# A change to a kernel

A Trainium2 kernel in raw Bass. Each change is traced through the code before it is run; then its result is given, and at the end why.

## The inputs

From the reference program:

~~~python
D_MODEL = 1024
BATCH = 1
SEQ = 256
DEPTH = 2
D_MIX = D_MODEL
HG_HEADS = 4
HG_DK = 128
HG_DV = 128
HG_W = HG_HEADS * HG_DV
HG_CHUNK = 64
NSA_HEADS = 8
NSA_KV_HEADS = 2
NSA_DH = 64
NSA_G = NSA_HEADS // NSA_KV_HEADS
NSA_W = NSA_HEADS * NSA_DH
KV_W = NSA_KV_HEADS * NSA_DH
CMP_BLOCK = 32
CMP_STRIDE = 16
CMP_HIDDEN = 128
SLC_BLOCK = 64
SLC_TOPK = 16
SLC_Q_BLOCK = 64
WINDOW = 512
Q_BLOCK = 128
FORCE_SCORE = 1e4
ROPE_THETA = 500000.0
ROPE_DIM = NSA_DH // 4
PLE_DIM = 256
RMS_EPS = 1e-6
IN_SPLITS = (HG_W,) * 5 + (NSA_W,) + (KV_W,) * 6 + (3 * NSA_HEADS, NSA_W)
IN_COLS = 5 * HG_W + NSA_W + 6 * KV_W + 3 * NSA_HEADS + NSA_W
N_EVEN = (DEPTH + 1) // 2
N_ODD = DEPTH // 2
LRU_WIDTH = D_MODEL // 2
LRU_HEADS = 8
LRU_HEAD_DIM = LRU_WIDTH // LRU_HEADS
LRU_CONV = 4
LRU_C = 8.0
LRU_MIN_RAD = 0.9
LRU_MAX_RAD = 0.999
SC_WIDTH = D_MODEL // 2
SC_CONV = 3
EVEN_IN = 2 * LRU_WIDTH + 3 * SC_WIDTH
SGU_WIDTH = D_MODEL // 2
SGU_HEADS = 8
CHUNK = 128
FOX_HEADS = 8
def setup_inputs(seed=0):
    out = dict(first_inputs(seed))
    for name, value in second_inputs(seed + 1).items():
        if name != "x":
            out[name + "_2"] = value
    return out
def setup_inputs(seed=0):
    import zlib
    import numpy as np
    out = dict(_drawn_inputs(seed))
    spreads = {}
    factors = {'hgrn_onorm_g': 4.602,
     'nsa_qnorm_g': 8.0,
     'nsa_knorm_g': 8.0,
     'cmp_pe': 4.902,
     'ple_norm_g': 5.378,
     'lru_ba_2': 8.0,
     'lru_bx_2': 5.257,
     'sgu_norm_2': 5.59,
     'fox_bf_2': 4.945,
     'sgu_b_2': 2.892}
    for name, (base, spread) in spreads.items():
        noise = np.random.default_rng([zlib.crc32(name.encode()), seed]).standard_normal(out[name].shape)
        drawn = base * np.exp(spread * noise) if base else spread * noise
        out[name] = __import__('jax').numpy.asarray(drawn.astype(out[name].dtype))
    for name, factor in factors.items():
        out[name] = (out[name] * factor).astype(out[name].dtype)
    return out
~~~

## The kernel

This version passes the check below. Parts that the changes do not touch are left out, as marked.

~~~python
from contextlib import ExitStack
import numpy as np
import concourse.bass as bass
from concourse import mybir
P = 128
T = 256
NT = T // P
D = 1024
ND = D // P
DEPTH = 2
HALF = 512
NH4 = HALF // P
# ... lines 13 to 21 left out
SLOTS = 3
PANEL = 2048
# ... lines 24 to 61 left out
    at = 0
# ... lines 63 to 117 left out
    def put(key, src, c0, n, split=True):
# ... lines 119 to 134 left out
LOADS, LOAD_NO, SPLIT_NO = panel_plan()
LANDED = []
# ... lines 137 to 140 left out
def build(nc, a, out):
    fills = {}
    bank_fills = [0] * 8
    with ExitStack() as ctx:
        def sb(name, cols, dt=F32):
            return ctx.enter_context(nc.sbuf_tensor(name, [P, cols], dt))
        sems = {}
        def sem(name):
            if name not in sems:
                sems[name] = ctx.enter_context(nc.semaphore(name))
            return sems[name]
        PS = ctx.enter_context(nc.psum_tensor("ps", [P, 4096], F32))
        ps = [PS[:, 512 * b:512 * (b + 1)] for b in range(8)]
        psum_full = [sem(f"psum_full{b}") for b in range(8)]
        psum_free = [sem(f"psum_free{b}") for b in range(8)]
        panel_landed = [sem(f"panel_landed{s}") for s in range(SLOTS)]
# ... lines 157 to 161 left out
        def v3(t, n, off=0):
            w = t.shape[1] - off
            return t[:, off:off + w].rearrange("p (n w) -> p n w", n=n)
        H = sb("residual", ND * T)
        XH, XL = sb("input_high", ND * T, F32R), sb("input_low", ND * T, F32R)
        SQ = sb("squares", ND * T)
        RAW = sb("panels", SLOTS * PANEL)
        HI, LO = sb("panels_high", SLOTS * PANEL, F32R), sb("panels_low", SLOTS * PANEL, F32R)
        Y = UW = XF = SQ
# ... lines 171 to 184 left out
        AD = sb("decay_diag", 1024)
# ... lines 186 to 203 left out
        SC = sb("cmp_scores", 256)
        SS = sb("small", 256)
        PCT = sb("cmp_probs_t", 256)
        VCB = sb("cmp_values", 512)
        HID = sb("cmp_hidden", 64)
        HIDV = sb("cmp_hidden_rep", P)
        KC = sb("cmp_k", 64)
        KCZ = sb("cmp_k_padded", 64)
# ... lines 212 to 217 stand in the diff
        raw, high_slots, low_slots = ([t[:, s * PANEL:(s + 1) * PANEL] for s in range(SLOTS)] for t in (RAW, HI, LO))
        def const(name):
            at, n = CONST_COLS[name]
            return CN[:, at:at + n]
        def vec(name, n=0, m=1):
            at = VEC_AT[name] + n
            return VC[:, at:at + m]
        h3, xf3, sq3, xh3, xl3 = (v3(t, ND) for t in (H, XF, SQ, XH, XL))
        ident = const("ident")
# ... lines 227 to 229 left out
        ad = AD[:, :].rearrange("p (h n t) -> p h n t", h=4, n=NT)
        ac = v3(AC, 4)
        vh = v3(VH, NT)
# ... lines 233 to 239 left out
        at = 0
# ... lines 241 to 248 left out
        vrows = v3(QN, 8)
        FINAL, OUT, TS = UK[:, :], KZ, SS[:, 0:8]
        def panel_size(n):
            name, l, *r = LOADS[n][0]
            return {"vv0": NKH * VV, "vv1": NKH * VV, "ff": ND * 8}.get(name, PANEL)
# ... lines 254 to 256 left out
        def free(name):
            return psum_free[fills[name][0]]
# ... lines 259 to 261 left out
        def bank(name):
            return ps[fills[name][0]]
# ... lines 264 to 286 left out
        sq_ready, sq_folded = sem("squares_ready"), sem("squares_folded")
# ... lines 288 to 305 left out
        kc_ready = sem("cmp_k_ready")
        cmp_shift_ready, cmp_exp_ready, cp_ready = (sem("cmp_shifted_ready"), sem("cmp_exp_ready"),
                                                    sem("cmp_probs_ready"))
        nmax_ready = sem("neg_max_ready")
        exps_ready = sem("exps_ready")
        p_ready = sem("probs_ready")
        sig_ready, gate_tanh_ready = sem("gate_sigmoids_ready"), sem("gate_tanh_ready")
# ... lines 313 to 318 stand in the diff
        down_done, half_done = sem("ffn_down_done"), sem("half_by_token_done")
        out_stored = sem("out_stored")
        gain_landed, token_out = sem("final_gain_landed"), sem("out_by_token_ready")
        token_squares, token_squares_added = sem("out_squares_ready"), sem("out_squares_added")
        token_rinv = sem("out_rinv_ready")
        dve_step, act_step = sem("vector_step"), sem("scalar_step")
        BF = sb("forget_bias", 1)
        glu = [v3(t, 4) for t in (SG, HZ)]
        ones, head_ones = const("ones"), const("head_ones")
# ... lines 328 to 331 left out
        unscaled_no = {n: i for i, n in enumerate(gains)}
# ... lines 333 to 336 left out
        ul, uh = ([U[:, (s * ND + c) * T:(s * ND + c + 1) * T] for c in range(ND)] for s in range(2))
        first_up = v3(KQ, 4)
        GH, GL = sb("ffn_hidden_high", 1024, F32R), sb("ffn_hidden_low", 1024, F32R)
        hidden = [v3(VH[:, par * 512:(par + 1) * 512], 2) for par in range(2)]
        gh3, gl3 = ([v3(t[:, par * 512:(par + 1) * 512], 2) for par in range(2)] for t in (GH, GL))
        block = ctx.enter_context(nc.Block())
        @block.tensor
        def _(pe):
# ... lines 345 to 352 left out
            def done(name, ins):
                order_of[name] = len(order_of)
                ins.then_inc(psum_full[fills[name][0]], 1)
                last_done[0] = name
            next_split = [SLOTS]
# ... lines 358 to 360 left out
            def freed(key, when, place):
                panel_free[key] = when
                while next_split[0] < len(SPLIT_KEYS):
                    q = next_split[0]
                    n = LOAD_NO[SPLIT_KEYS[q]]
# ... lines 366 to 372 left out
            def landed(key):
                n = LOAD_NO[key]
                pe.wait_ge(panel_landed[n % SLOTS], LANDED[n])
            def split(key):
                pe.wait_ge(low_ready, SPLIT_NO[key] + 1)
            def raw_panel(key, nk=ND, n=512):
                return raw[LOAD_NO[key] % SLOTS][:, 0:nk * n].rearrange("p (k n) -> p k n", k=nk)
# ... lines 380 to 395 left out
            def small_chunk(dst, w3, col, x3, nk=ND, m=P):
                for k in range(nk):
                    ins = pe.matmul(dst, w3[:, k, col:col + m], x3[:, k, :], start=(k == 0), stop=(k == nk - 1))
                return ins
# ... lines 400 to 414 left out
            def first_two(names, b, keys, nidx, sum_bank=0, sum_at=None):
                x = [(uh[k], ul[k]) if nidx in gains else (xh3[:, k, :], xl3[:, k, :]) for k in range(ND)]
                for i in range(2):
# ... lines 418 to 420 left out
                    for k in range(ND):
# ... lines 422 to 427 left out
                        for j in range(2):
                            ins = product3(ps[b[i]][:, j * T:(j + 1) * T],
                                           [t[:, k, j * P:(j + 1) * P] for t in parts(keys[i])],
                                           x[k], k == 0 and j == 0, True, skip_group_check=True)
                    if names:
                        done(names[i], ins)
# ... lines 434 to 436 left out
            def tokens(names, b, keys, cols=HALF, between=None):
                for n in range(NT):
                    begin(names[n], b + n)
                for h, key in enumerate(keys):
                    split(key)
                    for n in range(NT):
                        ins = by_token(ps[b + n][:, 0:cols], parts(key, NKH, cols), n, h)
                        if h == 1:
                            done(names[n], ins)
# ... lines 446 to 453 left out
            def norm_sum(nidx, b=0, quarters=range(4)):
                for g in quarters:
                    if g == 0:
                        begin(f"ms{nidx}", b)
                    pe.wait_ge(sq_ready, 4 * nidx + g + 1)
                    for c in (2 * g, 2 * g + 1):
                        ins = pe.matmul(ps[b][:, 0:T], ones, sq3[:, c, :], start=(c == 0), stop=(c == ND - 1))
                    if g == 3:
                        done(f"ms{nidx}", ins)
# ... lines 463 to 471 stand in the diff
            pe.wait_ge(const_landed, 16)
            pe.wait_ge(x_landed, 32)
            for g in range(4):
                begin(f"x{g}", g)
                for j in range(4):
                    c, n = 2 * g + j // 2, j % 2
                    ins = pe.transpose(ps[g][:, j * P:(j + 1) * P], xt[:, n, c * P:(c + 1) * P], ident)
                done(f"x{g}", ins)
            def scores(tag, u, q, keys, forget=None):
# ... lines 481 to 483 left out
                for n in range(NT):
                    w, c = (n + 1) * P, n * P
                    for r in range(2):
                        h = slice(64 * r, 64 * r + 64)
                        pe.matmul(ps[b[r]][:, c:c + w], q[h, n * P:(n + 1) * P], keys[h, r, 0:w],
                                  start=(n == 0), stop=True, tile_position=(64 * r, 0), skip_group_check=True)
                for r in range(2):
                    diagonal = ps[b[r]][:, 0:512].rearrange("p (n s) -> p n s", n=2)[:, :, 0:P]
                    ins = pe.matmul(diagonal, IDB[:, :], NGB[:, :].unsqueeze(1).to_broadcast([P, 2, P]),
                                    start=False, stop=True, skip_group_check=True)
                    if forget is None:
                        done(f"{tag}S{r}_{u}", ins)
                if forget is not None:
# ... lines 497 to 503 stand in the diff
                bb = pidx % 2
                pe.wait_ge(p_ready, pidx + 1)
                begin(f"{tag}A{u}", 6)
                for r in range(2):
                    pe.transpose(ps[6][:, r * T:r * T + P], probs[bb][0][:, r, :], ident)
                    ins = pe.transpose(ps[6][:, r * T + P:(r + 1) * T], probs[bb][1][:, r, 0:P], ident)
                done(f"{tag}A{u}", ins)
                begin(f"{tag}B{u}", 7)
                for r in range(2):
                    ins = pe.transpose(ps[7][:, r * P:(r + 1) * P], probs[bb][1][:, r, P:T], ident)
                done(f"{tag}B{u}", ins)
            def values(tag, u, pidx, vals, o, start, close=None):
# ... lines 516 to 518 left out
                for r in range(2):
                    pe.matmul(o[64 * r:64 * r + 64, :], vals(0, r), pt_lo[bb][:, r, :],
                              start=start, stop=True, skip_group_check=True)
                    ins = pe.matmul(o[64 * r:64 * r + 64, P:T], vals(1, r), pt_hi[bb][:, r, :],
                                    start=False, stop=True, skip_group_check=True)
                if close:
                    done(close, ins)
            def output(tag, l):
                for g in range(4):
# ... lines 528 to 530 left out
                    for ks in (range(0, 4), range(4, ND)):
                        for j in range(2):
                            for k in ks:
                                if g == 0:
                                    pe.wait_ge(y_ready, 4 * l + k // 2 + 1)
                                ins = product3(ps[b][:, j * T:(j + 1) * T],
                                               [t[:, k, j * P:(j + 1) * P] for t in parts(key)],
                                               tuple(t[:, k * T:(k + 1) * T] for t in ((GH, GL) if k < 4 else (XH, XL))),
                                               k == 0 and j == 0, True, skip_group_check=True)
                    done(f"{tag}{g}", ins)
# ... lines 541 to 545 left out
            for g in range((NVT + 3) // 4):
                begin(f"vec{g}", 4 + g)
                for j in range(min(4, NVT - 4 * g)):
                    r = min(P, NVEC - (4 * g + j) * P)
                    ins = pe.transpose(ps[4 + g][:, j * P:j * P + r], vrows[0:r, 4 * g + j, :], ident[0:r, 0:r])
# ... lines 551 to 554 left out
            for l in range(DEPTH):
# ... lines 556 to 775 left out
                def output_rows(g, ks):
# ... lines 777 to 780 left out
                    for j in range(2):
                        for k in ks:
                            pe.wait_ge(y_ready, 4 * l + k // 2 + 1)
                            ins = product3(ps[b][:, j * T:(j + 1) * T], [t[:, k, j * P:(j + 1) * P] for t in parts(key)],
                                           (xh3[:, k, :], xl3[:, k, :]), k == 0 and j == 0, True,
                                           skip_group_check=True)
# ... lines 787 to 820 left out
                for g in range(4):
# ... lines 822 to 825 left out
                    for j in range(2):
                        ins = small_chunk(ps[b][:, j * T:(j + 1) * T], raw_panel(("pp", l), 2, 1024),
                                          (2 * g + j) * P, ptr[:, l], nk=2)
                    done(f"pp{g}_{l}", ins)
# ... lines 830 to 835 left out
            for l in range(DEPTH):
                L = DEPTH + l
                todo = noting(L)
                if l == 0:
                    def panels(*names):
                        for name, b in names:
                            for g in range(2):
                                two_chunks(f"{name}{g}", b + g, (f"{name}{g}", L),
                                           normed=nidx if (name, g) == ("ga", 0) else None)
                    first_two(["xa0", "xa1"], (1, 2), [("xa0", L), ("xa1", L)], nidx, 0, (0, 7))
                    panels(("ga", 5))
                    pe.wait_ge(bd_landed, 64)
                    for name, w, b in (("lr", 0, (7, 0)), ("li", 512, (1, 2))):
                        for g in range(2):
# ... lines 850 to 855 left out
                            done(f"{name}{g}", ins)
                    panels(("cp", 3), ("vb", 5), ("bp", 1))
                    normed_last[nidx] = "bp1"
                else:
                    first_two(["fq0", "fq1"], (1, 2), [("fq0", L), ("fq1", L)], nidx, 0, (1, 2))
                    for g in range(2):
# ... lines 862 to 868 stand in the diff
                    pe.wait_ge(sgu_landed, 16)
                    for g in range(2):
                        begin(f"wt{g}", (7, 2)[g])
                        for j in range(4):
                            hd = 4 * g + j
                            ins = pe.transpose(ps[(7, 2)[g]][:, j * P:(j + 1) * P],
                                               PT[:, hd * P:(hd + 1) * P], ident)
                        done(f"wt{g}", ins)
                    todo(("wt",))
                    for g in range(2):
# ... lines 879 to 890 stand in the diff
                        begin(f"sg{g}", b)
                        for j in range(2):
                            for n in range(NT):
                                for r in range(2):
                                    hd = 4 * g + 2 * j + r
                                    s = j * T + n * P
                                    ins = pe.matmul(ps[b][64 * r:64 * r + 64, s:s + P],
                                                    QN[:, n * 512 + hd * 64:n * 512 + (hd + 1) * 64],
                                                    AD[:, hd * P:(hd + 1) * P], start=True, stop=True)
                        done(f"sg{g}", ins)
# ... lines 901 to 913 left out
                    def output_rows(g, ks):
                        key, b = (f"wo{g}", L), out_banks[g]
# ... lines 916 to 918 left out
                        for j in range(2):
                            for k in ks:
                                pe.wait_ge(y_ready, 4 * L + k // 2 + 1)
                                ins = product3(ps[b][:, j * T:(j + 1) * T], [t[:, k, j * P:(j + 1) * P] for t in parts(key)],
                                               (xh3[:, k, :], xl3[:, k, :]), k == 0 and j == 0, True,
                                               skip_group_check=True)
                        if ks[-1] == ND - 1:
                            done(f"wm_{l}_{g}", ins)
# ... lines 927 to 978 left out
                def down_by_token(par, w, close):
                    for n in range(NT):
                        t = slice(n * P, (n + 1) * P)
                        for h in range(2):
                            for k in range(2):
                                ins = product3(ps[4 + 2 * n + h][:, :], (gh3[par][:, k, t], gl3[par][:, k, t]),
                                               [part[:, k, h * 512:(h + 1) * 512] for part in w], False, True,
                                               skip_group_check=True)
# ... lines 987 to 990 left out
                def down(par, i, close=False, first=False):
# ... lines 992 to 1002 left out
                    for g in range(4):
                        if first:
                            begin(f"down{g}_{l}", 4 + g)
                        for j in range(2):
                            c = slice((2 * g + j) * P, (2 * g + j + 1) * P)
                            for k in range(2):
                                ins = product3(ps[4 + g][:, j * T:(j + 1) * T], [w[i][:, k, c] for i in range(2)],
                                               (gh3[par][:, k, :], gl3[par][:, k, :]),
                                               first and j == 0 and k == 0, True,
                                               skip_group_check=True)
# ... lines 1013 to 1046 left out
        def _(act):
            steps = [0]
            def link(ins):
                steps[0] += 1
                ins.then_inc(act_step, 1)
                act.wait_ge(act_step, steps[0])
            def f(dst, src, func, **kw):
                return nc.scalar.activation(dst, src, func, **kw)
            def copy_out(name, dst, src):
                full(act, name)
                nc.scalar.copy(dst, src).then_inc(free(name), 1)
            def high_part(n, slot, size=PANEL, when=None, landed=None):
                if landed is None:
                    landed = LANDED[n]
                act.wait_ge(panel_landed[n % SLOTS], landed)
                if when is not None:
                    act.wait_ge(*when)
                nc.scalar.copy(high_slots[slot][:, 0:size], raw[n % SLOTS][:, 0:size]).then_inc(high_ready, 1)
# ... lines 1065 to 1078 left out
            def input_high(nidx):
                for c in range(ND):
                    act.wait_ge(xf_ready, 8 * nidx + c + 1)
                    nc.scalar.copy(xh3[:, c, :], xf3[:, c, :]).then_inc(xh_ready, 1)
# ... lines 1083 to 1095 left out
            def square(g):
                f(sq3[:, 2 * g:2 * g + 2, :], h3[:, 2 * g:2 * g + 2, :], ACT.Square).then_inc(sq_ready, 1)
            def squares(nidx, ready, between=None, quarters=range(4)):
                if 3 in quarters and (nidx == 0 or nidx not in gains):
                    log_exp()
                for g in quarters:
# ... lines 1102 to 1104 left out
                    f(sq3[:, 2 * g:2 * g + 2, :], h3[:, 2 * g:2 * g + 2, :], ACT.Square).then_inc(sq_ready, 1)
# ... lines 1106 to 1109 left out
            def norm(nidx):
                full(act, f"ms{nidx}")
                f(RINV[:, :], bank(f"ms{nidx}")[:, 0:T], ACT.Ln, bias=EPSC[:, 0:1],
                  scale=1.0 / D).then_inc(free(f"ms{nidx}"), 1)
                drained(act, f"ms{nidx}")
# ... lines 1115 to 1117 left out
            def head_rinv(names, dst, width, n):
                for j, name in enumerate(names):
                    full(act, name)
                    w = n // len(names)
                    f(dst[:, j * w:(j + 1) * w], bank(name)[:, 0:w], ACT.Ln, bias=EPSC[:, 0:1],
                      scale=1.0 / width).then_inc(free(name), 1)
                drained(act, names[-1])
                return f(dst, dst, ACT.Exp, scale=-0.5)
            def exps(tag, u, pidx):
# ... lines 1127 to 1130 left out
                for r in range(2):
# ... lines 1132 to 1136 left out
                    ins.then_inc(free(name), 1)
# ... lines 1138 to 1161 left out
            for l in range(DEPTH):
# ... lines 1163 to 1194 left out
                for place, step, *arg in agenda[l]:
# ... lines 1196 to 1205 left out
                    elif step == "copy":
                        name, dst = f"{arg[0]}_{l}", dest[arg[0]]
                        copy_out(name, dst, bank(name)[:, 0:dst.shape[1]])
                        if arg[0] == "nq1":
                            drained(act, name)
                            f(SQ[:, 0:1024], QN[:, :], ACT.Square).then_inc(qsq_ready, 1)
                    elif step == "blocks":
# ... lines 1213 to 1219 left out
                        ins.then_inc(free(name), 1)
# ... lines 1221 to 1225 left out
                    elif step == "gates":
                        for n in range(NT):
# ... lines 1228 to 1230 left out
                            f(gates[:, n, :], bank(name)[:, 2 * P:VV], ACT.Exp, scale=-1.0).then_inc(free(name), 1)
# ... lines 1232 to 1240 left out
                    elif step == "k_pad":
# ... lines 1242 to 1248 left out
                        ins.then_inc(free(name), 1)
# ... lines 1250 to 1262 left out
                    elif step == "o_square":
# ... lines 1264 to 1266 left out
                        f(SQ[:, 0:1024], QP[:, :], ACT.Square).then_inc(osq_ready, 1)
# ... lines 1268 to 1272 left out
                    elif step == "cmp_softmax":
                        act.wait_ge(cmp_shift_ready, l + 1)
                        f(SC[:, :], SC[:, :], ACT.Exp).then_inc(cmp_exp_ready, 1)
# ... lines 1276 to 1305 left out
                for g in range(4):
# ... lines 1307 to 1309 left out
                    f(Y[:, s], bank(name)[:, :], ACT.Sigmoid).then_inc(free(name), 1)
# ... lines 1311 to 1315 left out
            for l in range(DEPTH):
                if l == 0:
# ... lines 1318 to 1332 left out
                    for g in range(2):
                        full(act, f"ga{g}")
                        f(SG[:, g * 512:(g + 1) * 512], bank(f"ga{g}")[:, :],
                          ACT.Gelu_apprx_tanh).then_inc(free(f"ga{g}"), 1)
                        split_after(f"ga{g}")
                    for name, dst, bias in (("lr", HZ, "lru_ba_2"), ("li", NZ, "lru_bx_2")):
                        for g in range(2):
# ... lines 1340 to 1344 left out
                            ins.then_inc(free(f"{name}{g}"), 1)
# ... lines 1346 to 1374 left out
                else:
# ... lines 1376 to 1387 left out
                    for g in range(2):
# ... lines 1389 to 1391 left out
                        nc.scalar.copy(kz[64:128, g, 1, :, :], src[64:128]).then_inc(free(f"fk{g}"), 1)
# ... lines 1393 to 1397 left out
                    for place, step, *arg in agenda[DEPTH + l]:
# ... lines 1399 to 1402 left out
                        elif step == "zg":
                            for n in range(NT):
                                full(act, f"zg{n}")
                                f(QN[:, n * 512:(n + 1) * 512], bank(f"zg{n}")[:, :],
                                  ACT.Gelu_apprx_tanh).then_inc(free(f"zg{n}"), 1)
# ... lines 1408 to 1421 left out
                        elif step == "zu":
                            g = arg[0]
                            full(act, f"zu{g}")
                            f(SG[:, g * 512:(g + 1) * 512], bank(f"zu{g}")[:, :],
                              ACT.Gelu_apprx_tanh).then_inc(free(f"zu{g}"), 1)
# ... lines 1427 to 1514 left out
        def _(dve):
            steps = [0]
            V = nc.vector
            def step(ins):
                steps[0] += 1
                ins.then_inc(dve_step, 1)
            def settle():
                dve.wait_ge(dve_step, steps[0])
            def link(ins):
                step(ins)
                settle()
            def wide(col, shape):
                return col.to_broadcast(shape)
            def normed(nidx, gain, g0):
# ... lines 1529 to 1531 left out
                def chunk_low(c):
                    dve.wait_ge(xh_ready, 8 * nidx + c + 1)
                    V.tensor_tensor(xl3[:, c, :], xf3[:, c, :], xh3[:, c, :].bitcast(F32),
                                    ALU.subtract).then_inc(xn_ready, 1)
# ... lines 1536 to 1542 left out
            def unscaled_low(nidx, g):
                for c in (2 * g, 2 * g + 1):
                    dve.wait_ge(uh_ready, 8 * unscaled_no[nidx] + c + 1)
                    V.scalar_tensor_tensor(ul[c], h3[:, c, :], vec(gains[nidx][0], gains[nidx][1] + c),
                                           uh[c].bitcast(F32), ALU.mult, ALU.subtract).then_inc(u_ready, 1)
# ... lines 1548 to 1553 left out
            def scale_out(name, dst, factor=None):
                full(dve, name)
                scaled(dst, bank(name)[:, :], factor).then_inc(free(name), 1)
            def mixed_low(m, i):
                s = slice(i * 512, (i + 1) * 512)
                dve.wait_ge(yh_ready, 4 * m + i + 1)
                high, low = (GH, GL) if m == DEPTH and i < 2 else (XH, XL)
                V.tensor_tensor(low[:, s], Y[:, s], high[:, s].bitcast(F32), ALU.subtract).then_inc(y_ready, 1)
            def low_part(n, slot, count, size=PANEL):
                dve.wait_ge(high_ready, count)
                V.tensor_tensor(low_slots[slot][:, 0:size], raw[n % SLOTS][:, 0:size], high_slots[slot][:, 0:size].bitcast(F32),
                                ALU.subtract).then_inc(low_ready, 1)
            next_low = [0]
            def split_low(place, most=len(SPLIT_KEYS)):
                while next_low[0] < most and next_low[0] in high_from and high_from[next_low[0]] <= place:
                    q = next_low[0]
                    n = LOAD_NO[SPLIT_KEYS[q]]
                    low_part(n, q % SLOTS, q + 1, panel_size(n))
# ... lines 1572 to 1584 left out
            def normalise(tag, u, pidx, gate=None):
# ... lines 1586 to 1592 left out
                                         s4.rearrange("p (n r) -> p n r", n=NT), gate, ALU.mult))
                for n in range(NT):
                    w = (n + 1) * P
                    ins = V.tensor_tensor(probs[bb][n], probs[bb][n],
                                          s4[:, 2 * n:2 * n + 2].unsqueeze(2).to_broadcast([P, 2, w]), ALU.mult)
                ins.then_inc(p_ready, 1)
            def fold(nidx, g):
# ... lines 1600 to 1609 stand in the diff
                V.tensor_tensor(H[:, s], H[:, s], bank(name)[:, :], ALU.add).then_inc(free(name), 1)
            def add_odd_output(nidx):
                add_quarter("wm_1_0", 0)
                split_after("wm_1_0")
                unscaled_low(nidx, 0)
                add_quarter("wm_1_1", 1)
                add_quarter("wm_1_2", 2)
# ... lines 1617 to 1651 left out
            for t in (AD, AB, KZ, KCZ):
                V.memset(t[:, :], 0.0)
            step(V.memset(ZR[:, :], 0.0))
# ... lines 1655 to 1657 left out
            for g in range(4):
                full(dve, f"x{g}")
                V.tensor_copy(H[:, g * 512:(g + 1) * 512], bank(f"x{g}")[:, :]).then_inc(free(f"x{g}"), 1)
# ... lines 1661 to 1701 left out
            for l in range(DEPTH):
# ... lines 1703 to 1718 left out
                def level(n, g):
# ... lines 1720 to 1731 left out
                    elif n == NBLK_LVL:
# ... lines 1733 to 1736 left out
                        ins.then_inc(free(name), 1)
# ... lines 1738 to 1763 left out
                for place, kind, *arg in agenda[l]:
# ... lines 1765 to 1809 left out
                    elif kind == "hidden":
# ... lines 1811 to 1813 left out
                        V.tensor_tensor(HID[:, :], bank(f"hid_{l}")[:, 0:64], SS[:, 0:64],
                                        ALU.mult).then_inc(free(f"hid_{l}"), 1)
                        drained(dve, f"hid_{l}")
                        V.tensor_copy(HIDV[:, :].rearrange("p (g r c) -> p g r c", g=2, r=4),
                                      HID[:, 32:64].rearrange("p (g c) -> p g c", g=2).unsqueeze(2)
                                      .to_broadcast([P, 2, 4, 16])).then_inc(hidden_ready, 1)
                    elif kind == "cmp_kv":
                        full(dve, f"vc_{l}")
                        V.tensor_tensor(v3(VCB, 8), const("head16").unsqueeze(2).to_broadcast([P, 8, 64]),
                                        bank(f"vc_{l}")[:, 0:64].unsqueeze(1).to_broadcast([P, 8, 64]),
                                        ALU.mult).then_inc(free(f"vc_{l}"), 1)
# ... lines 1825 to 1837 left out
                    elif kind == "cmp_softmax":
# ... lines 1839 to 1846 left out
                        V.tensor_tensor(s4, by_tile("cmp_neg"),
                                        bank(name)[:, 0:256].rearrange("p (n h c) -> p n h c", n=NT, h=8),
                                        ALU.add).then_inc(free(name), 1)
                        drained(dve, name)
                        link(V.tensor_reduce(r2, s3, AX_X, ALU.max))
                        V.tensor_tensor(s3, s3, r2.unsqueeze(2).to_broadcast([P, 16, 16]),
                                        ALU.subtract).then_inc(cmp_shift_ready, 1)
# ... lines 1854 to 1868 left out
                    elif kind == "on_half":
                        name = f"on0_{l}"
                        full(dve, name)
                        V.scalar_tensor_tensor(Y[:, 1024:1536], bank(name)[:, :], 0.5, NZ[:, 0:512],
                                               ALU.mult, ALU.mult).then_inc(free(name), 1)
# ... lines 1874 to 1890 left out
                    elif kind == "on":
                        name = f"on1_{l}"
                        full(dve, name)
                        V.scalar_tensor_tensor(Y[:, 1536:2048], bank(name)[:, :], 0.5, NZ[:, 512:1024],
                                               ALU.mult, ALU.mult).then_inc(free(name), 1)
# ... lines 1896 to 1910 left out
                for g in range(4):
# ... lines 1912 to 1915 left out
                    V.tensor_tensor(H[:, s], H[:, s], Y[:, s], ALU.add).then_inc(h_ready, 1)
# ... lines 1917 to 1925 left out
            for l in range(DEPTH):
                if l == 0:
# ... lines 1928 to 1956 left out
                    V.scalar_tensor_tensor(QR[:, :], UW[:, 0:1024], 1.0, QR[:, :], ALU.add,
# ... lines 1958 to 1960 left out
                    for c in range(4):
                        s = slice(c * T, (c + 1) * T)
                        step(V.tensor_tensor_scan(UW[:, 1024 + c * T:1024 + (c + 1) * T], QN[:, s], QR[:, s], 0.0,
                                                  ALU.mult, ALU.add))
# ... lines 1965 to 1967 left out
                    settle()
                    for g in range(2):
                        s = slice(g * 512, (g + 1) * 512)
                        V.tensor_tensor(Y[:, s], UW[:, 1024 + g * 512:1024 + (g + 1) * 512], SG[:, s],
# ... lines 1972 to 1975 left out
                    for g in range(2):
                        drained(dve, f"cp{g}")
                        full(dve, f"vb{g}")
                        V.tensor_tensor(QP[:, g * 512:(g + 1) * 512], bank(f"vb{g}")[:, :],
                                        KQ[:, g * 512:(g + 1) * 512], ALU.mult).then_inc(free(f"vb{g}"), 1)
# ... lines 1981 to 1984 left out
                    for g in range(2):
                        dve.wait_ge(conv_ready, 3 + g)
                        step(taps(None, g, lambda j: QP[:, (2 * g + j) * T:(2 * g + j + 1) * T], AD,
                                  "sconv_w_2", 3))
                    settle()
                    for g in range(2):
                        full(dve, f"bp{g}")
                        V.tensor_tensor(Y[:, 1024 + g * 512:1024 + (g + 1) * 512], bank(f"bp{g}")[:, :],
                                        AD[:, g * 512:(g + 1) * 512], ALU.mult).then_inc(free(f"bp{g}"), 1)
# ... lines 1994 to 1996 left out
                        mixed_low(DEPTH, i)
                    split_after("bp1")
                else:
                    split_after("down3_0")
                    normed(nidx, "mix1_norm_2", 0)
                    for name in ("fq0", "fq1", "fk0", "fk1"):
# ... lines 2003 to 2012 stand in the diff
                    link(V.tensor_scalar(SC[0:8, :], SC[0:8, :], 0.0, None, ALU.min))
                    dve.wait_ge(act_part, 5)
# ... lines 2015 to 2024 stand in the diff
                            row_max("f", arg[0], 8 * DEPTH + arg[0])
                        elif kind == "normalise":
                            normalise("f", arg[0], 8 * DEPTH + arg[0])
                        elif kind == "zg":
                            dve.wait_ge(act_part, 6)
                            V.tensor_reduce(NT16[:, :], NZ[:, :].rearrange("p (q d) -> p q d", d=64), AX_X,
                                            ALU.add).then_inc(dve_part, 1)
                        elif kind == "zg_norm":
                            dve.wait_ge(act_part, 7)
                            V.tensor_tensor(QN[:, :].rearrange("p (q d) -> p q d", d=64),
                                            QN[:, :].rearrange("p (q d) -> p q d", d=64),
                                            NT16[:, :].unsqueeze(2).to_broadcast([P, 16, 64]),
                                            ALU.mult).then_inc(sgu_ready, 1)
                        elif kind == "wt":
                            for g in range(2):
                                full(dve, f"wt{g}")
                                V.tensor_tensor(AD[:, g * 512:(g + 1) * 512].rearrange("p (j t) -> p j t", j=4),
                                                v3(bank(f"wt{g}"), 4),
                                                const("upper").unsqueeze(1).to_broadcast([P, 4, P]),
                                                ALU.mult).then_inc(free(f"wt{g}"), 1)
                        elif kind in ("sg0", "sg1"):
# ... lines 2046 to 2049 left out
                            for j in range(2):
                                c = 2 * g + j
                                ins = V.scalar_tensor_tensor(
                                    v3(HZ, 4)[:, c, :].rearrange("p (n t) -> p n t", n=NT),
                                    bank(kind)[:, j * T:(j + 1) * T].rearrange("p (n t) -> p n t", n=NT),
                                    vec("sgu_norm_2", c), v3(AC, 4)[:, c:c + 1, :].to_broadcast([P, NT, P]),
                                    ALU.mult, ALU.add)
                            ins.then_inc(free(kind), 1)
# ... lines 2058 to 2066 left out
                        elif kind == "fo":
                            g = arg[0]
                            full(dve, f"fo{g}")
                            V.tensor_copy(Y[:, 1024 + g * 512:1024 + (g + 1) * 512],
                                          bank(f"fo{g}")[:, :]).then_inc(free(f"fo{g}"), 1)
# ... lines 2072 to 2086 left out
                def rounds(par, i, first=False, last=False):
# ... lines 2088 to 2138 left out
                    V.tensor_tensor(gl3[par], hidden[par], gh3[par].bitcast(F32), ALU.subtract).then_inc(act_ready, 1)
# ... lines 2140 to 2149 left out
            for n in range(NT):
                b = fills[f"res{n}0"][0]
                dve.wait_ge(token_squares, n + 1)
                V.tensor_tensor(TS[:, 4 + n:5 + n], TS[:, 2 * n:2 * n + 1], TS[:, 2 * n + 1:2 * n + 2],
                                ALU.add).then_inc(token_squares_added, 1)
# ... lines 2155 to 2165 left out
        def _(sp):
# ... lines 2167 to 2173 left out
            def load_panel(n):
# ... lines 2175 to 2191 left out
                for c, m in parts:
                    sp.dma_start(dst[:, :, at:at + m],
                                 w[:, c:c + m].rearrange("(k p) n -> p k n", p=P)).then_inc(panel_landed[n % SLOTS], 16)
# ... lines 2195 to 2206 left out
            sp.dma_start(BF[0:8, 0:1], a["fox_bf_2"].rearrange("a h -> h a")).then_inc(bias_landed, 16)
            def ffn(l):
                n0, q0 = LOAD_NO[("gate", l, 0)], SPLIT_NO[("gate", l, 0)]
                def round_loads(par, i):
                    for kind in range(3):
# ... lines 2212 to 2220 left out
                        sp.dma_start(dst, src).then_inc(panel_landed[n % SLOTS], 16)
# ... lines 2222 to 2227 left out
            for n, (key, *_) in enumerate(LOADS):
# ... lines 2229 to 2244 left out
                if name == "fk0":
                    sp.dma_start(FINAL, a["final_norm_2"].unsqueeze(0).to_broadcast([P, D])).then_inc(gain_landed, 16)
                    sp.dma_start(PT[:, 0:1024].rearrange("p (h s) -> p h s", h=8),
                                 a["sgu_w_2"][0].rearrange("h t s -> t h s")).then_inc(sgu_landed, 16)
                    for h in range(8):
                        r, c = h % 2, h // 2
                        sp.dma_start(AC[64 * r:64 * r + 64, c * P:(c + 1) * P],
                                     a["sgu_b_2"][0, h:h + 1, :].to_broadcast([64, P])).then_inc(bt_landed, 16)
# ... lines 2253 to 2275 left out
~~~

## The check

Each version is built for the chip and then run in the instruction-level simulator with its race detector on. The run must end, and the outputs must be finite and agree with the reference within bounds. A version can fail by a data race, a semaphore race, a deadlock, NaN or inf, wrong values, a read of memory that it has not written, or a refusal by the build. The simulator fills memory that was never written with NaN and refuses most reads of bytes that still belong to an earlier tile. The race detector takes semaphore waits and drains, with what follows from them, as order. Queue order serves between TensorE's matmuls and transposes, except in the row-tile case below; on another engine it does not order a compute instruction's write after an earlier compute instruction's read, whatever the distance. It also counts as data races, when nothing orders them, two engines on one PSUM bank and 32-partition quadrant, reads included; two matmuls from different row tiles of one tiling mode into one bank and quadrant; and two Pool instructions in which different Q7 cores both read or both write the same 16 partitions, the cores being counted from each operand's start partition. A wait on an engine's compute instruction covers its earlier compute instructions. Most reads of SBUF or PSUM bytes last written under another tensor's name are refused, padding included.

## Change 1, to the kernel above

~~~diff
--- before.py
+++ after.py
@@ -212,6 +212,10 @@
         NM = sb("neg_max", 8)
         SM = sb("prob_sums", 8)
         PP = FK
+        FP = VCB[:, 0:T]
+        FWT = sb("forget_weights", ND * 40, F32R)
+        FW = FWT[:, :].rearrange("p (k n) -> p k n", k=ND)
+        ONR = sb("ones_rounded", P, F32R)
         HP = NZ[:, 0:256]
         ZR = sb("zeros", P)
         NT16 = sb("head_stats", 16)
@@ -313,6 +317,7 @@
         conv_ready = sem("conv_first_tap_ready")
         act_part = sem("scalar_part_ready")
         dve_part = sem("vector_part_ready")
+        forget_weights_ready = sem("forget_weights_ready")
         forget_ready, sgu_ready, y_ready = sem("forget_ready"), sem("sgu_ready"), sem("mixed_ready")
         taps_ready, first_back_done = sem("ffn_first_taps_ready"), sem("ffn_second_taps_done")
         silu_ready, act_ready = sem("ffn_silu_ready"), sem("ffn_hidden_ready")
@@ -463,9 +468,7 @@
             def folded_sum(nidx, b=0):
                 begin(f"ms{nidx}", b)
                 pe.wait_ge(sq_folded, nidx)
-                for c in range(2):
-                    ins = pe.matmul(ps[b][:, 0:T], ones, sq3[:, c, :], start=(c == 0), stop=(c == 1))
-                done(f"ms{nidx}", ins)
+                done(f"ms{nidx}", pe.matmul(ps[b][:, 0:T], ones, sq3[:, 0, :], start=True, stop=True))
             def product(name, b, n, lhs, rhs):
                 begin(name, b)
                 done(name, pe.matmul(ps[b][:, 0:n], lhs, rhs, start=True, stop=True))
@@ -497,7 +500,7 @@
                     for r in range(2):
                         for n in range(NT):
                             w, c = (n + 1) * P, n * P
-                            ins = pe.matmul(ps[b[r]][:, c:c + w], ones[0:8, :], forget[:, r, 0:w],
+                            ins = pe.matmul(ps[b[r]][:, c:c + w], ONR[0:40, :], forget[:, r, 0:w],
                                             start=False, stop=True, skip_group_check=True)
                         done(f"{tag}S{r}_{u}", ins)
             def turn(tag, u, pidx):
@@ -862,7 +865,13 @@
                         two_chunks(f"fk{g}", 3 + g, (f"fk{g}", L), normed=nidx if g == 0 else None)
                     landed(("ff", L))
                     begin("fl", 7)
-                    done("fl", small_chunk(ps[7][0:8, 0:T], raw_panel(("ff", L), ND, 8), 0, xf3, m=8))
+                    pe.wait_ge(forget_weights_ready, 1)
+                    for k in range(ND):
+                        pe.matmul(ps[7][0:40, 0:T], FW[:, k, :], xh3[:, k, :], start=(k == 0), stop=True,
+                                  skip_group_check=True)
+                        ins = pe.matmul(ps[7][0:40, T:2 * T], FW[:, k, :], xl3[:, k, :], start=False, stop=True,
+                                        skip_group_check=True)
+                    done("fl", ins)
                     release(("ff", L))
                     tokens(["zg0", "zg1"], 0, [("zg0", L), ("zg1", L)])
                     todo(("zg",))
@@ -879,12 +888,12 @@
                         two_chunks(f"zu{g}", 5 + g, (f"zu{g}", L))
                         todo(("zu", g))
                     todo(("zg_norm",))
-                    pe.wait_ge(forget_ready, 1)
+                    pe.wait_ge(forget_ready, 2)
                     drained(pe, "fq1")
                     drained(pe, "fk1")
                     def unit(u):
                         scores("f", u, QR[:, u * T:(u + 1) * T], kz[:, u // 2, :, u % 2, :],
-                               UW[0:8, :].rearrange("p (h t) -> p h t", h=8)[:, 2 * u:2 * u + 2, :])
+                               v3((GH, GL)[u // 2], 4)[0:40, 2 * (u % 2):2 * (u % 2) + 2, :])
                         todo(("scores", u))
                     def mix_tokens(g):
                         b = 6 + g
@@ -1600,10 +1609,10 @@
                 dve.wait_ge(sq_ready, 4 * nidx + g + 1)
                 settle()
                 ins = V.tensor_tensor(SQ[:, 0:512], SQ[:, 0:512], SQ[:, g * 512:(g + 1) * 512], ALU.add)
+                step(ins)
                 if g == 3:
-                    ins.then_inc(sq_folded, 1)
-                else:
-                    step(ins)
+                    settle()
+                    V.tensor_tensor(SQ[:, 0:T], SQ[:, 0:T], SQ[:, T:2 * T], ALU.add).then_inc(sq_folded, 1)
             def add_quarter(name, g):
                 full(dve, name)
                 s = slice(g * 512, (g + 1) * 512)
@@ -2003,10 +2012,22 @@
                         if name[:2] == "fq":
                             scale_out(name, QR[:, int(name[2]) * 512:(int(name[2]) + 1) * 512], 0.125)
                         split_after(name)
+                        if name == "fq1":
+                            n = LOAD_NO[("ff", DEPTH + l)]
+                            src = raw[n % SLOTS][:, 0:ND * 8].rearrange("p (k n) -> p k n", k=ND)
+                            step(V.tensor_scalar(FWT[:, :], AD[:, 0:ND * 40], 0.0, None, ALU.mult))
+                            dve.wait_ge(panel_landed[n % SLOTS], LANDED[n])
+                            settle()
+                            link(V.tensor_copy(FW[:, :, 0:8], src))
+                            V.tensor_tensor(FW[:, :, 32:40], src, FW[:, :, 0:8].bitcast(F32),
+                                            ALU.subtract).then_inc(forget_weights_ready, 1)
+                    step(V.memset(FP[0:40, :], 0.0))
+                    step(V.tensor_copy(ONR[0:40, :], ones[0:40, :]))
                     dve.wait_ge(bias_landed, 16)
                     full(dve, "fl")
-                    V.tensor_scalar(SC[0:8, :], bank("fl")[0:8, 0:T], BF[0:8, 0:1], None,
-                                    ALU.add).then_inc(free("fl"), 1)
+                    link(V.tensor_scalar(SC[0:8, :], bank("fl")[0:8, 0:T], BF[0:8, 0:1], None, ALU.add))
+                    link(V.tensor_tensor(SC[0:8, :], SC[0:8, :], bank("fl")[0:8, T:2 * T], ALU.add))
+                    V.tensor_tensor(SC[0:8, :], SC[0:8, :], bank("fl")[32:40, 0:T], ALU.add).then_inc(free("fl"), 1)
                     drained(dve, "fl")
                     V.scalar_tensor_tensor(SS[0:8, :], SC[0:8, :], -1.0, SC[0:8, :], ALU.mult,
                                            ALU.min).then_inc(dve_part, 1)
@@ -2015,10 +2036,12 @@
                     link(V.tensor_tensor(SC[0:8, :], SS[0:8, :], SC[0:8, :], ALU.subtract))
                     link(V.tensor_tensor_scan(PCT[0:8, :], ones[0:8, 0:1].to_broadcast([8, T]), SC[0:8, :], 0.0,
                                               ALU.mult, ALU.add))
-                    V.tensor_tensor(UW[0:8, :].rearrange("p (h t) -> p h t", h=8),
-                                    PCT[0:8, :].unsqueeze(1).to_broadcast([8, 8, T]),
-                                    ident[0:8, 0:8].unsqueeze(2).to_broadcast([8, 8, T]),
-                                    ALU.mult).then_inc(forget_ready, 1)
+                    link(V.tensor_copy(FP[0:8, :].bitcast(F32R), PCT[0:8, :]))
+                    link(V.tensor_tensor(FP[32:40, :], PCT[0:8, :], FP[0:8, :], ALU.subtract))
+                    for i, t in enumerate((GH, GL)):
+                        V.tensor_tensor(v3(t, 4)[0:40], FP[0:40, :].unsqueeze(1).to_broadcast([40, 4, T]),
+                                        const("sum_of_four")[0:40, 4 * i:4 * i + 4].unsqueeze(2).to_broadcast([40, 4, T]),
+                                        ALU.mult).then_inc(forget_ready, 1)
                     split_after("fl")
                     for place, kind, *arg in agenda[DEPTH + l]:
                         if kind == "scores":
~~~

### Trace

1. Hunks in order.
- Allocation: `FP = VCB[:, 0:T]`; new `FWT` (320 F32R columns, 1280 B), `FW` as [P, 8, 40], `ONR` (128 F32R columns, 512 B).
- Semaphore `forget_weights_ready`.
- `folded_sum`: one matmul over `sq3[:, 0, :]`.
- `scores`: stationary `ONR[0:40, :]` in place of `ones[0:8, :]`.
- `fl`: F32R products in `ps[7][0:40, 0:512]`.
- `forget_ready` wait goes to 2; moving operand from `GH`/`GL` rows 0:40.
- `fold`: an extra add at g == 3.
- Vector: builds FW after fq1, zeroes FP, fills ONR, sums three pieces of `fl`.
- Vector: FP high/low split, masked copies into GH and GL.

2. Space. The growth is 1792 B per partition, under 2 KiB. Many allocations are left out, so no total can be formed.

3. Fold. Does the sum still cover eight chunks? Each trip adds `SQ[:, g*512:(g+1)*512]` into 0:512, leaving two T-wide halves. At g == 3, `step(ins)` then `settle()` completes that add, and the new add puts T:2T onto 0:T and raises `sq_folded`. PE waits for `sq_folded >= nidx` and reads SQ columns 0:256. The final add reads and writes the same 0:T elementwise. Later SQ writers that wait on the ms bank are behind PE, which is behind `sq_folded`. Count and value hold.

4. FW bytes. `V.tensor_scalar(FWT, AD[:, 0:320], 0.0, None, mult)` writes all 320 columns. AD was zeroed by `for t in (AD, AB, KZ, KCZ)` and rewritten by the second block's l == 0 taps, which were settled. Its contents are finite if the run so far is finite, so the product is zero. `wt` overwrites AD later on the same engine; a settle after the step closes that write after read.
`settle()` stands before the copy into 0:8, and `link` stands before the subtraction reads 0:8. Both inputs of the subtraction start at partition 0. Columns 8:32 stay zero.

5. Panel wait. DVE now waits for the `ff` panel right after fq1, before its `split_after` of fk0 and fk1. Could the load need DVE work that comes later? PE consumes fq0, fq1, fk0, fk1, ff. If LOADS keeps this order, ff reuses fq1's raw slot with SLOTS = 3. Its raw bytes are last needed by `low_part` for fq1, which PE's `fq1` products already required. fk1's slot was fq0's, likewise split. The SP lines with the waits and the order of LOADS are left out, so this rests on the order of consumption. No printed line forms a cycle.
Is the raw slot reused while DVE reads it? `release(("ff", L))` stands after matmuls behind `pe.wait_ge(forget_weights_ready, 1)`, and that increment covers both DVE reads.

6. `fl` on PE. Are xh3 and xl3 ready? fk0 is called with `normed=nidx` and runs earlier on the same queue, using those operands. k = 0: the first matmul has start=True on columns 0:256 and clears bits for bank 7, quadrants 0 and 1. The second, columns 256:512 with start=False, finds clear bits and overwrites, as the Trainium skill on PSUM says. k = 1..7 accumulate in both halves. Both groups write the same 40 partitions and disjoint columns, and only the first matmul has start=True, so no second clear arises. M = 40, N = 256, 2 KiB per partition: one bank.
Values: rows 0:8 left are hi·xh, rows 0:8 right are hi·xl, rows 32:40 left are lo·xh. Only lo·xl is dropped.

7. Evacuation. `link` the first with bias, `link` the second from T:2T, the third reads `bank("fl")[32:40, 0:T]` and raises free. Each has one PSUM input. The third has SBUF at partition 0 and PSUM at 32; the Trainium skill's quadrant rule concerns two SBUF inputs, and the described compiler check also compares SBUF inputs. Eight lanes from a start of 32 are aligned. Bank 7 goes to `wt0` only through free("fl"). `drained(dve, "fl")` then orders the SC read.

8. FP. The memset covers rows 0:40 and is stepped; links follow before `FP[0:8, :].bitcast(F32R)` is written. `link` again, then `FP[32:40]` is PCT minus FP, inputs both at partition 0, output at 32. `link` closes it before the mask products. Rows 8:32 remain zero. VCB's printed uses are in the first block's layers, whose results passed through H.

9. Mask. Does `const("sum_of_four")` select head h in rows h and 32 + h? Its definition is left out. Required: column h is 1 at p = h and 32 + h, zero at other p in 0:8 and 32:40. A mask summing four 32-row groups (p % 32 == c) does this; a mask over r in the (g r c) layout with 16-wide c also does, because rows 16 + h of FP are zero. A mask p // 4 == c would be wrong. The choice of rows 32:40 and the zero fill fits the first two. This stays the open value question.

10. GH and GL. i = 0 writes heads 0..3 in GH, i = 1 heads 4..7 in GL, each raising `forget_ready`; PE waits for 2. u = 0 reads GH blocks 0,1; u = 1 GH 2,3; u = 2 GL 0,1; u = 3 GL 2,3: heads 2u and 2u + 1. Earlier use of GH/GL is the previous FFN and `m == DEPTH` mixing, complete before this layer's norm. The next FFN writes come after these scores have been turned into outputs. `mixed_low` with m = 3 reads XH and writes XL, so it does not touch them. ONR[0:40] was written earlier on DVE, covered by the same wait. UW is no longer written or read here.

11. Row tiles. In `scores`, q products for r = 1 sit at `tile_position=(64, 0)` with K = 64 and write b[1]. The forget product now has K = 40, which may take a 64-row tile at row 0, the same mode, into b[1]. Formerly K = 8 would be a smaller tile. Does something order them? Between them each bank gets the `IDB` diagonal matmul over all 128 rows, which is not a row tile of that mode, so queue order holds from q to diagonal and from diagonal to forget. The next unit's q products come after `begin`, behind the bank's release. The pair closes by that chain, provided the detector follows it transitively.

12. Precision. The weights and x are split in two, the scanned sum PCT is split in two and multiplied by exact ones or zeros. GH rows 32:40 round only the small remainder. K = 40 sums high and low rows, giving the scan again, broadcast to 128 queries as before. Both operands of each new matmul are F32R.

13. Weighing. No certain fault was found. The least closed places are the mask constant (step 9), the earlier panel wait (step 5) and the 64-row tile pair (step 11). The riskiest new access is PE's read of GH/GL and ONR rows 0:40, closed by `pe.wait_ge(forget_ready, 2)`. The forecast is that the version runs to its end and agrees with the reference.

Verdict before the run: it passes the check (chance of passing: 77 in 100).

### Result

The version failed with a data race.

~~~text
PsumBankConflict: PSUM bank conflict (core 0): PE WRITE(ps) and the earlier PE WRITE(ps) both use PSUM bank 3, partitions 0-31, and nothing orders them: the earlier instruction is PE instruction #5851 and engine PE is only synchronized with PE instructions through #5751. PSUM collision: two Tensor Engine matmuls from different row tiles (stationary operands at SBUF partitions 64 and 0, tiling mode 64x128) write the same PSUM bank quadrant (partitions 0-127 and 0-127) without ordering. The PE array runs different row tiles of one tiling mode concurrently; on trn2 this is NRT error 1004 (PSUM_COLLISION) at 4 or more fp32 columns per matmul and silently wrong sums at 1-2 columns.
Prior Instruction I-5796 :  PE Matmult out=[dt.float32@ps_set+1664:[[4096, 128], [1, 256]]] in=[dt.float32@k_padded_set+131584:[[2048, 64], [1, 256]], dt.float32@q_rope_set+65664:[[1024, 64], [1, 128]]] start_tensor_calc=False stop_tensor_calc=True tile_size=(64, 128) tile_position=(64, 0) 
Current Instruction I-5801 :  PE Matmult out=[dt.float32@ps_set+1536:[[4096, 128], [1, 128]]] in=[dt.float32r@ffn_hidden_high_set+256:[[1024, 40], [1, 128]], dt.float32r@ones_rounded_set:[[128, 40], [1, 128]]] start_tensor_calc=False stop_tensor_calc=True tile_size=(64, 128) tile_position=(0, 0) 
~~~

## Trying a fix

Step 11 named this pair but closed it by queue order through the diagonal matmul, and the check rejects that. The earlier write, I-5796, is the q product for r = 1: 64 rows at position (64, 0), column 1664, in bank 3. The current write, I-5801, is the forget product: `ONR[0:40, :]` has 40 rows, so it takes a tile of 64 at (0, 0), column 1536, in the same bank and quadrants. The former `ones[0:8, :]` likely took a 32-row tile, another mode. The change to 40 rows set the fault off. A repair has to leave the 64-row mode. Two 8-row products at 0 and 32 would be different row tiles of one mode again. All 128 rows, zero outside the two groups, match the `IDB` matmul. The `fl` products already contract 128 rows.

~~~diff
--- before.py
+++ after.py
@@ -501,5 +501,5 @@
                         for n in range(NT):
                             w, c = (n + 1) * P, n * P
-                            ins = pe.matmul(ps[b[r]][:, c:c + w], ONR[0:40, :], forget[:, r, 0:w],
+                            ins = pe.matmul(ps[b[r]][:, c:c + w], ONR[:, :], forget[:, r, 0:w],
                                             start=False, stop=True, skip_group_check=True)
                         done(f"{tag}S{r}_{u}", ins)
@@ -894,5 +894,5 @@
                     def unit(u):
                         scores("f", u, QR[:, u * T:(u + 1) * T], kz[:, u // 2, :, u % 2, :],
-                               v3((GH, GL)[u // 2], 4)[0:40, 2 * (u % 2):2 * (u % 2) + 2, :])
+                               v3((GH, GL)[u // 2], 4)[:, 2 * (u % 2):2 * (u % 2) + 2, :])
                         todo(("scores", u))
                     def mix_tokens(g):
@@ -2022,6 +2022,6 @@
                             V.tensor_tensor(FW[:, :, 32:40], src, FW[:, :, 0:8].bitcast(F32),
                                             ALU.subtract).then_inc(forget_weights_ready, 1)
-                    step(V.memset(FP[0:40, :], 0.0))
-                    step(V.tensor_copy(ONR[0:40, :], ones[0:40, :]))
+                    step(V.memset(FP[:, :], 0.0))
+                    step(V.tensor_copy(ONR[:, :], ones))
                     dve.wait_ge(bias_landed, 16)
                     full(dve, "fl")
@@ -2040,6 +2040,6 @@
                     link(V.tensor_tensor(FP[32:40, :], PCT[0:8, :], FP[0:8, :], ALU.subtract))
                     for i, t in enumerate((GH, GL)):
-                        V.tensor_tensor(v3(t, 4)[0:40], FP[0:40, :].unsqueeze(1).to_broadcast([40, 4, T]),
-                                        const("sum_of_four")[0:40, 4 * i:4 * i + 4].unsqueeze(2).to_broadcast([40, 4, T]),
+                        V.tensor_tensor(v3(t, 4), FP[:, :].unsqueeze(1).to_broadcast([P, 4, T]),
+                                        const("sum_of_four")[:, 4 * i:4 * i + 4].unsqueeze(2).to_broadcast([P, 4, T]),
                                         ALU.mult).then_inc(forget_ready, 1)
                     split_after("fl")
~~~

The forget product now spans the whole array, so it is no longer a second row tile of the 64-row mode, and queue order serves as it does for the `IDB` matmul. FP, ONR, GH and GL already have 128 partitions, so no space or semaphore count changes. Rows 40 to 127 of FP are zero and add nothing if the constant is finite there. The left-out definition of `sum_of_four` remains the main risk, since wrong values could have been hidden by the race. Chance of passing: 86 in 100.

The patched version passed the check.

The run confirms that products over all 128 rows clear the collision and that the values agree; the patched version was not run on a chip. The patch cures the fault and keeps the change's split, adding no wait and giving up no printed overlap. "A repair has to leave the 64-row mode" is too strong: a semaphore wait between the two products would also order them. The patch relied on rows 40 to 127 of the left-out `sum_of_four`.

## Why change 1 failed

Queue order serves between TensorE's matmuls and transposes except across row tiles of one tiling mode in one bank and quadrant. The rule is in the check and in the message, and the PSUM page of the Trainium skill reports the same collision as measured. A full-array matmul issued between two row tiles gave no order here. What protected these lines before was `ones[0:8, :]`, whose 8 rows gave a smaller tile, likely another tiling mode. No version was run on a chip, so whether the `IDB` matmul would keep the two apart there is not shown.

The trace in hindsight. Step 11 went wrong. It found the pair and the mode, then closed it with "queue order holds from q to diagonal and from diagonal to forget", "provided the detector follows it transitively". That chain was assumed. No wait is printed in `scores` between the `tile_position=(64 * r, 0)` products and the forget products. Its remark that 8 rows had been a smaller tile was the clue to what protected the old code.

Step 13 then listed this place as the last of three open ones, after the mask constant and the panel wait, and named PE's read of GH/GL and ONR as the riskiest new access; its forecast of a pass was false. In the patched version `sum_of_four` still supplies the mask and the panel wait is unchanged, so neither was a fault in the simulator. The step 2 total of 1792 B is right.

To carry over. When a change alters how many partitions a matmul contracts over, recompute its row-tile size and compare it with every other matmul into the same PSUM bank and quadrant. If two different row tiles share a tiling mode, look for a semaphore wait or a drain that orders them, and do not count an intervening full-array matmul as order.
